# A change to a kernel

A Trainium2 kernel in raw Bass. Each change is traced through the code before it is run; then its result is given, and at the end why.

## The inputs

From the reference program:

~~~python
D_MODEL = 1024
BATCH = 1
SEQ = 256
DEPTH = 1
DA_GROUPS = ((128, 1), (512, 4), (2048, 16))
DA_HEADS = 4
DA_HEAD_DIM = 128
DA_WIDTH = DA_HEADS * DA_HEAD_DIM
DA_BLOCK = 128
GLA_HEADS = 4
GLA_KEY_DIM = D_MODEL // 2
GLA_VALUE_DIM = D_MODEL
GLA_DK = GLA_KEY_DIM // GLA_HEADS
GLA_DV = GLA_VALUE_DIM // GLA_HEADS
GLA_GATE_RANK = 16
GLA_GATE_NORMALIZER = 16.0
GLA_CHUNK = 64
N_EXPERTS = 32
TOP_K = 4
D_FF = D_MODEL
SWIGLU_ALPHA = 1.702
SWIGLU_LIMIT = 7.0
MOE_BLOCK = 128
RMS_EPS = 1e-5
NEG_INF = -1e30
IN_SPLITS = (3 * len(DA_GROUPS) * DA_WIDTH, GLA_KEY_DIM, GLA_KEY_DIM, GLA_VALUE_DIM,
             GLA_VALUE_DIM, GLA_GATE_RANK, 2 * D_MODEL)
IN_WIDTH = sum(IN_SPLITS)
IN_OFFSETS = tuple(sum(IN_SPLITS[:i + 1]) for i in range(len(IN_SPLITS) - 1))
kernel_name = "hybrid_dilated_gla_moe_block"
_drawn_inputs = setup_inputs
def setup_inputs(seed: int = 0) -> dict:
    key = jax.random.key(seed)
    ks = jax.random.split(key, 17)
    f32 = jnp.float32
    def nrm(k, shape, fan_in):
        return jax.random.normal(k, shape, f32) * (fan_in ** -0.5)
    def gain(k, shape):
        return 1.0 + 0.02 * jax.random.normal(k, shape, f32)
    def small(k, shape, scale):
        return scale * jax.random.normal(k, shape, f32)
    return {
        'x': jax.random.normal(ks[0], (BATCH, SEQ, D_MODEL), f32),
        'ln1_w': gain(ks[1], (DEPTH, D_MODEL)),
        'w_in': nrm(ks[2], (DEPTH, D_MODEL, IN_WIDTH), D_MODEL),
        'w_gk2': nrm(ks[3], (DEPTH, GLA_GATE_RANK, GLA_KEY_DIM), GLA_GATE_RANK),
        'b_gk2': small(ks[4], (DEPTH, GLA_KEY_DIM), 0.1),
        'gla_norm_w': gain(ks[5], (DEPTH, GLA_DV)),
        'w_proj_a': nrm(ks[6], (DEPTH, DA_WIDTH, D_MODEL), DA_WIDTH),
        'w_proj_b': nrm(ks[7], (DEPTH, GLA_VALUE_DIM, D_MODEL), GLA_VALUE_DIM),
        'w_out': nrm(ks[8], (DEPTH, D_MODEL, D_MODEL), D_MODEL),
        'ln2_w': gain(ks[9], (DEPTH, D_MODEL)),
        'w_router': nrm(ks[10], (DEPTH, D_MODEL, N_EXPERTS), D_MODEL),
        'b_router': small(ks[11], (DEPTH, N_EXPERTS), 0.01),
        'w_up': nrm(ks[12], (DEPTH, N_EXPERTS, D_MODEL, 2 * D_FF), D_MODEL),
        'b_up': small(ks[13], (DEPTH, N_EXPERTS, 2 * D_FF), 0.02),
        'w_down': nrm(ks[14], (DEPTH, N_EXPERTS, D_FF, D_MODEL), D_FF),
        'b_down': small(ks[15], (DEPTH, N_EXPERTS, D_MODEL), 0.02),
        'lnf_w': gain(ks[16], (D_MODEL,)),
    }
def setup_inputs(seed=0):
    import zlib
    import numpy as np
    out = dict(_drawn_inputs(seed))
    spreads = {}
    factors = {'b_up': 5.306, 'b_down': 6.133, 'lnf_w': 2.859}
    for name, (base, spread) in spreads.items():
        noise = np.random.default_rng([zlib.crc32(name.encode()), seed]).standard_normal(out[name].shape)
        drawn = base * np.exp(spread * noise) if base else spread * noise
        out[name] = __import__('jax').numpy.asarray(drawn.astype(out[name].dtype))
    for name, factor in factors.items():
        out[name] = (out[name] * factor).astype(out[name].dtype)
    return out
~~~

## The kernel

This version passes the check below. Parts that the changes do not touch are left out, as marked.

~~~python
from contextlib import ExitStack
import concourse.bass as bass
from concourse import mybir
ALU = mybir.AluOpType
ACT = mybir.ActivationFunctionType
AX_X = mybir.AxisListType.X
F32 = mybir.dt.float32
F32R = mybir.dt.float32r
BF16 = mybir.dt.bfloat16
I32 = mybir.dt.int32
P = 128
D = 1024
SEQ = 256
TT = SEQ // P
KT = D // P
GROUPS = ((128, 1), (512, 4), (2048, 16))
NG = len(GROUPS)
NH = 4
DK = 128
DV = 256
# ... lines 21 to 23 left out
E = 32
TOPK = 4
CAP = 64
EPS = 1e-5
# ... lines 28 to 30 left out
PIECES = 3
CHUNK = 4096
RING = 6
QKV_CHUNKS = 3 * NG
C_GQ, C_GK, C_GV, C_GOG, C_MERGE, C_PA, C_PB, C_WO, DENSE = 9, 10, 11, 13, 15, 19, 20, 22, 24
UNITS = 2 * DENSE
PROJ_UNITS = 2 * C_PA
U_PA, U_PB, U_WO = 2 * C_PA, 2 * C_PB, 2 * C_WO
NATURAL = tuple(c for c in range(DENSE) if (c < QKV_CHUNKS and c % 3 == 2) or C_GV <= c < C_MERGE or c >= C_WO)
HALF = CHUNK // 2
DENSE_RING = 2
SPLITS = 3
UNROLL = 4
TURNS = E // UNROLL
UP_CHUNKS, DOWN_CHUNKS = 4, 2
# ... lines 46 to 51 left out
NEXT = MAX_ROUNDS * E
# ... lines 53 to 55 left out
def layer(nc, x, ln1_w, w_in, w_gk2, b_gk2, gla_norm_w, w_proj_a, w_proj_b, w_out,
          ln2_w, w_router, b_router, w_up, b_up, w_down, b_down, lnf_w, out):
    ctx = ExitStack()
    with ctx:
        def sb(name, shape, dt=F32):
            return ctx.enter_context(nc.sbuf_tensor(name, shape, dt))
        def sem(name):
            return ctx.enter_context(nc.semaphore(name))
        ring = sb("ring", [P, RING, CHUNK])
# ... lines 65 to 68 left out
        h_sb = sb("h_sb", [P, TT, D])
        xnT = sb("xnT", [P, KT, SEQ])
        arena = sb("arena", [P, 19712])
        arena_at = nc.sbuf_base - 19712 * 4
        QK0, V0, MERGE0, TMP0, STATE0 = 0, 6144, 0, 4096, 8192
        G0, T0 = 9216, 15360
        def at(offset, count):
            return arena[:, offset:offset + count]
# ... lines 77 to 80 left out
        mergeT = at(MERGE0, 4096).rearrange("p (m t) -> p m t", m=16)
# ... lines 82 to 84 left out
        q_edge = at(TMP0 + 2560, 512).rearrange("p (h t) -> p h t", h=NH)
        state = at(STATE0, 1024).rearrange("p (h e) -> p h e", h=NH)
        gqT = at(G0, 1024)
# ... lines 88 to 99 stand in the diff
        dist = at(T0, 384).bitcast(I32)
        dmod = at(T0 + 384, 384).bitcast(I32)
        pick_i = at(T0 + 768, NEXT).bitcast(I32)
# ... lines 103 to 107 left out
        xs2p = at(0, 3072).bitcast(BF16).rearrange("p (n t c) -> p n t c", n=PIECES, t=TT)
        xs2 = at(TMP0, 2048).rearrange("p (t c) -> p t c", t=TT)
        xres = [at(TMP0 + 2048, D), at(G0 + 4096, D)]
# ... lines 111 to 115 left out
        xin = moe(1024).rearrange("p (b k s) -> p b k s", b=2, k=KT)
        glu_c, sig_c, lin_c, act_c, actT = (moe(512) for _ in range(5))
        sel_g = moe(2 * TT * CAP).rearrange("p (t s) -> p t s", t=TT)
        def moe_r(name, shape, count):
# ... lines 120 to 125 stand in the diff
        gates = at(G0 + 5440, TT * NEXT).rearrange("p (t n) -> p t n", t=TT)
        selT_f = at(G0 + 5760, SEQ)
        masks = sb("masks", [P, NG, 384], BF16)
        ident = sb("ident", [P, P])
        before = sb("before", [P, P], BF16)
        ones = sb("ones", [P, P], BF16)
        causal = sb("causal", [P, P], I32)
        slot_no = sb("slot_no", [P, P])
        pick = sb("pick", [P, NEXT])
        vec_r = sb("vec_r", [KT + NH, P])
        vecT = sb("vecT", [P, 2 * KT + NH])
        ln2P = sb("ln2P", [P, KT])
# ... lines 138 to 140 left out
        router_b = sb("router_b", [P, E])
        gla_w = sb("gla_w", [P, DV])
        lnf = at(G0 + 4096, 1024)
# ... lines 144 to 150 stand in the diff
        a_sum = sb("a_sum", [P, 2])
        a_inv = sb("a_inv", [P, 2])
# ... lines 153 to 155 left out
        logit = sb("logit", [P, TT, E])
        top8 = sb("top8", [P, TT, 8])
        over = sb("over", [P, TT, E])
        tied = sb("tied", [P, TT, E])
        n_over = sb("n_over", [P, TT])
        n_tied = sb("n_tied", [P, TT, E])
        taken = sb("taken", [P, TT, E])
        taken_b = sb("taken_b", [P, TT, E], BF16)
        gate = sb("gate", [P, TT, E])
        gsum = sb("gsum", [P, TT])
        ginv = sb("ginv", [P, TT])
        place1 = sb("place1", [P, TT, E])
        most = sb("most", [1, 4])
# ... lines 169 to 171 left out
        pickL = sb("pickL", [P, UNROLL, CAP], BF16)
        ones64 = sb("ones64", [P, CAP])
        ps = [ctx.enter_context(nc.psum_tensor(f"ps{i}", [P, 512], F32)) for i in range(8)]
# ... lines 175 to 177 left out
        ln2P_in = sem("ln2P_in")
        x_in = [sem(f"x_in{t}") for t in range(TT)]
        first_half_in, last_part_in, ln1_in = sem("first_half_in"), sem("last_part_in"), sem("ln1_in")
        vec_in, glr_in, gk2_in, bias_in, router_in, glaw_in, lnf_in = (
            sem(n) for n in ("vec_in", "glr_in", "gk2_in", "bias_in", "router_in", "glaw_in", "lnf_in"))
        ident_ok, dist_ok, const_ok, mask_ok = (sem(n) for n in ("ident_ok", "dist_ok", "const_ok", "mask_ok"))
# ... lines 184 to 186 left out
        w_high_ok, w_low_ok, x_high_ok, x_low_ok = (
            sem(n) for n in ("w_high_ok", "w_low_ok", "x_high_ok", "x_low_ok"))
        proj_done, proj_out, tile_done = sem("proj_done"), sem("proj_out"), sem("tile_done")
        oa_high_ok, oa_low_ok, ob_low_ok, mixed_low_ok = (
# ... lines 191 to 193 left out
        glr_ps, glr_ok, z_ps, gl_abs, gl_log, gl_cum, gl_e, gl_diff, gl_ops = (
            sem(n) for n in ("glr_ps", "glr_ok", "z_ps", "gl_abs", "gl_log", "gl_cum", "gl_e", "gl_diff", "gl_ops"))
        att_zero, att_ps, kT_ps, att_ok, kn_ok, upd_ps, state_ok, o_ps, o_out = (
            sem(n) for n in ("att_zero", "att_ps", "kT_ps", "att_ok", "kn_ok", "upd_ps", "state_ok",
                             "o_ps", "o_out"))
        sig_ok, o_ssq, o_root, o_norm, obT_ps, obT_ok = (
            sem(n) for n in ("sig_ok", "o_ssq", "o_root", "o_norm", "obT_ps", "obT_ok"))
        h2_ok, h2_ssq, h2_root, h2_rstd, xs2_ok, x2T_ps, x2T_ok = (
            sem(n) for n in ("h2_ok", "h2_ssq", "h2_root", "h2_rstd", "xs2_ok",
                             "x2T_ps", "x2T_ok"))
# ... lines 204 to 209 stand in the diff
        sel_g_ok = sem("sel_g_ok")
        sel_ok, pick_ok, xin_ps, xin_ok, selT_ps, selT_out, selT_ok = (
            sem(n) for n in ("sel_ok", "pick_ok", "xin_ps", "xin_ok", "selT_ps", "selT_out", "selT_ok"))
        glu_ok, sig_done, act_ok, actT_ps, actT_ok = (
            sem(n) for n in ("glu_ok", "sig_done", "act_ok", "actT_ps", "actT_ok"))
        y_out, y_ok, scat_ps, scat_ok = (sem(n) for n in ("y_out", "y_ok", "scat_ps", "scat_ok"))
        last_ssq, last_root, stored = sem("last_ssq"), sem("last_root"), sem("stored")
        last_rstd, out_ok = sem("last_rstd"), [sem(f"out_ok{t}") for t in range(TT)]
        dve_step, dve_turn, act_step = (sem(n) for n in ("dve_step", "dve_turn", "act_step"))
# ... lines 219 to 233 left out
        def half_chunk(u):
            c = u // 2
            tiles = 4 if c == C_PA else KT
# ... lines 237 to 239 left out
            cols = HALF // tiles
            return w[:, :, (u % 2) * cols:(u % 2) * cols + cols]
        def split_w(u, part):
            tiles = 4 if u // 2 == C_PA or u // 2 in NATURAL else KT
            return w_split[:, u % SPLITS, part, :].rearrange("p (k n) -> p k n", k=tiles)
# ... lines 245 to 253 stand in the diff
              .then_inc(chunk_in[n % PLACES], 16)
        def load_down(sp, e, d, n):
            rows = w_down[0, bass.ds(e, 1), d * 512:d * 512 + 512, :]
# ... lines 257 to 263 left out
        def _(sp):
            sp.dma_start(h_sb[:, 0, :], x[0, 0:P, :]).then_inc(x_in[0], 16)
            def small_loads():
# ... lines 267 to 276 left out
                sp.dma_start(ln2P[:, :].rearrange("p (c s) -> p c s", s=2),
                             ln2_w[0].rearrange("(c p s) -> p c s", p=P, s=2)).then_inc(ln2P_in, 16)
            for c in range(DENSE):
                if c == DENSE_RING:
                    small_loads()
                if c >= DENSE_RING:
                    sp.wait_ge(w_low_ok, 2 * (c - DENSE_RING + 1))
                dst = ring[:, c % DENSE_RING, :].rearrange("p (k n) -> p k n", k=4 if c == C_PA else KT)
                if c == 0:
                    sp.dma_start(dst[:, :, 0:256], dense_src(0)[:, :, 0:256]).then_inc(first_half_in, 16)
# ... lines 287 to 304 stand in the diff
                    load_up(sp, e, c, n + c)
            def down_chunks(e, base, n):
                for d in range(DOWN_CHUNKS):
                    sp.wait_ge(chunk_used, base + (n + d - PLACES + 1))
# ... lines 309 to 338 left out
        def _(pool):
# ... lines 340 to 346 left out
            pool.iota(slot_no[:, :], [[0, 2], [1, CAP]], base=0, channel_multiplier=0,
                      allow_small_or_imprecise_dtypes=True).then_inc(const_ok, 1)
            pool.memset(ones[:, :], 1.0).then_inc(const_ok, 1)
            pool.memset(before[:, :], 1.0).then_inc(const_ok, 1)
            pool.memset(causal[:, :], 1).then_inc(const_ok, 1)
            pool.memset(ones64[:, :], 1.0).then_inc(const_ok, 1)
            pool.wait_ge(const_ok, 5)
            pool.memset(bias_p[PIECES * E:P, :], 0.0).then_inc(const_ok, 1)
            pool.wait_ge(const_ok, 6)
            pool.affine_select(out=before[:, :], in_=before[:, :], compare_op=ALU.is_gt, fill=0.0, base=0,
                               pattern=[[1, P]], channel_multiplier=-1).then_inc(const_ok, 1)
# ... lines 358 to 364 stand in the diff
                    m = masks[:, g, cols]
                    pool.affine_select(out=m, in_=m, compare_op=ALU.is_ge, fill=NEG, base=base,
                                       pattern=[[-1, n]], channel_multiplier=1).then_inc(mask_ok, 1)
            pool.wait_ge(mask_ok, 1 + 2 * NG)
            m = masks[:, 0, P:384]
            pool.affine_select(out=m, in_=m, compare_op=ALU.is_ge, fill=NEG, base=GROUPS[0][0] - P,
                               pattern=[[1, SEQ]], channel_multiplier=-1).then_inc(mask_ok, 1)
            pool.wait_ge(at_o, NH)
            pool.memset(resets, 1.0).then_inc(resets_ok, 1)
            pool.wait_ge(resets_ok, 1)
# ... lines 375 to 387 stand in the diff
            act.dma_start(ln1_r, ln1_w[0].rearrange("(k p) -> k p", p=P)).then_inc(ln1_in, 16)
            act.wait_ge(eps_ok, 1)
# ... lines 390 to 406 left out
            for n in range(4):
                t, j = n // 2, n % 2
                act.wait_ge(xT_ok, n + 1)
                part = (slice(4 * j, 4 * j + 4), slice(t * P, t * P + P))
# ... lines 411 to 482 left out
            for u in range(UNITS):
# ... lines 484 to 514 left out
                if u == S_OBT:
                    for j, bank in enumerate((3, 4, 5, 2)):
                        act.wait_ge(obT_ps, j + 1)
                        act.activation(ob_high[:, 2 * j:2 * j + 2, :],
                                       ps[bank][:, :].rearrange("p (k t) -> p k t", k=2), ACT.Copy).then_inc(obT_ok, 1)
# ... lines 520 to 544 stand in the diff
            act.wait_ge(turns_ok, 1)
            last_turn = act.value_load(turns_i[0:1, 0:1], min_val=TURNS - 1, max_val=TURNS * MAX_ROUNDS - 1)
            def one_hot_out(n1, par):
# ... lines 548 to 582 left out
        def _(dve):
            steps = [0]
            def then(ins):
                steps[0] += 1
                ins.then_inc(dve_step, 1)
                dve.wait_ge(dve_step, steps[0])
# ... lines 589 to 622 left out
            def prepare(u):
# ... lines 624 to 644 left out
                    dve.tensor_copy(bias_p[E:2 * E, :], tmp_b)
                if u == 8:
# ... lines 647 to 694 stand in the diff
                    dve.wait_ge(mask_ok, 2 + 2 * NG)
                dve.wait_ge(at_score, h + 1)
# ... lines 697 to 746 left out
            for u in range(UNITS):
                if U_PB <= u < U_WO:
                    n = u - U_PB
                    m = 2 * n
                    part = mergeT[:, KT + m:KT + m + 2, :]
# ... lines 752 to 761 stand in the diff
                if u >= S_ATT and u < S_ATT + 2 * NH:
                    h, odd = (u - S_ATT) // 2, (u - S_ATT) % 2
# ... lines 764 to 801 left out
                if u == S_GLA + 2:
                    dve.wait_ge(o_out, 4)
                    for t in range(TT):
                        for h in range(NH):
                            o = g_o[:, t, h * DV:h * DV + DV]
                            n = NH * t + h
                            squares = at(TMP0 + 2048 + n * DV, DV)
# ... lines 809 to 833 left out
                if U_PA <= u < U_PB:
                    dve.wait_ge(proj_done, u + 1)
                    dve.wait_ge(proj_out, PROJ_UNITS)
                    for n in (2 * (u - U_PA), 2 * (u - U_PA) + 1):
# ... lines 838 to 861 stand in the diff
                    dve.tensor_scalar(sel[:, t, :], slot_no[:, 0:CAP], slots[:, t, bass.ds(n, 1)], None,
                                      ALU.is_equal).then_inc(sel_ok, 1)
            def choose_gated(n):
# ... lines 865 to 889 stand in the diff
                then(dve.scalar_tensor_tensor(out=most[:, r:r + 1],
                                              in0=most[:, 0:1], scalar=float(CAP * r), in1=most[:, r - 1:r],
                                              op0=ALU.is_gt, op1=ALU.add))
            rounds = most[:, MAX_ROUNDS - 1:MAX_ROUNDS]
# ... lines 894 to 904 stand in the diff
            then(ins)
            last_turn = dve.value_load(turns_i[0:1, 0:1], min_val=TURNS - 1, max_val=TURNS * MAX_ROUNDS - 1)
            def add_scattered(q, n4q):
                dve.wait_ge(scat_ps, n4q)
                part = h_sb[:, q // 2, (q % 2) * 512:(q % 2) * 512 + 512]
                dve.tensor_tensor(part, ps[6 + q % 2][:, :], part, ALU.add).then_inc(scat_ok, 1)
# ... lines 911 to 977 left out
        def _(pe):
            def mm(dst, lhsT, rhs, start, stop):
                return pe.matmul(dst, lhsT, rhs, start=start, stop=stop, skip_group_check=True)
# ... lines 981 to 993 left out
            def product(dst, lhsT, rhs, first, last):
                mm(dst, lhsT[1], rhs[0], first, False)
                mm(dst, lhsT[0], rhs[1], False, False)
                return mm(dst, lhsT[0], rhs[0], False, last)
# ... lines 998 to 1021 left out
            def branch_a(u):
# ... lines 1023 to 1033 left out
                ins.then_inc(proj_done, 1)
            def branch_b(u):
                pe.wait_ge(w_low_ok, u + 1)
                pe.wait_ge(ob_low_ok, 4)
                for m in range(2):
                    dst = ps[B_BANK[u - U_PB]][:, m * SEQ:m * SEQ + SEQ]
                    for k in range(KT):
# ... lines 1041 to 1059 stand in the diff
                for g in range(NG):
                    mm(ps[3][:, g * P:g * P + P], qkT[:, 0, g, h, 0:P], qkT[:, 1, g, h, 0:P], True, True)
                for g in range(NG):
# ... lines 1063 to 1085 left out
            def gla_scores(t):
                for h in range(NH):
                    cols = slice(h * SEQ + t * P, h * SEQ + t * P + P)
# ... lines 1089 to 1107 left out
            for u in range(PROJ_UNITS):
# ... lines 1109 to 1153 left out
                if u == S_OBT:
                    pe.wait_ge(o_norm, TT * NH)
                    for j, bank in enumerate((3, 4, 5, 2)):
                        for n in range(4):
                            k, t = 2 * j + n // 2, n % 2
                            ins = pe.transpose(ps[bank][:, n * P:n * P + P], g_o[:, t, k * P:k * P + P], ident[:, :])
# ... lines 1160 to 1198 stand in the diff
            def gather():
                for k in range(KT):
                    for n in range(PIECES * TT):
                        ins = mm(ps[4][:, k * CAP:k * CAP + CAP], xs2p[:, n // TT, n % TT, k * P:k * P + P],
                                 sel[:, n % TT, :], n == 0, n == PIECES * TT - 1)
                ins.then_inc(xin_ps, 1)
            def one_hot_transposed(n_gated):
                pe.wait_ge(sel_g_ok, n_gated)
# ... lines 1207 to 1216 stand in the diff
                for piece in range(2):
                    for half in range(2):
                        rows = slice(half * CAP, half * CAP + CAP)
# ... lines 1220 to 1225 left out
            def bias(bank, n, first):
                for half in range(2):
                    mm(half_bank(bank, half), pickL[:, n, :],
# ... lines 1229 to 1239 stand in the diff
                            for half in range(2):
                                col = (2 * s + side) * D + half * 512
                                ins = mm(half_bank(side, half), xin[:, m % 2, 2 * c + s, :], w[:, col:col + 512],
                                         False, c == UP_CHUNKS - 1 and s == 1)
                    ins.then_inc(chunk_used, 1)
            def down(i, u, last):
                first = down_end(u, last) - DOWN_CHUNKS
# ... lines 1247 to 1259 left out
            def expert_pe(i, u, last=False, last_pair=False):
# ... lines 1261 to 1267 left out
                if not last:
                    pe.wait_ge(xin_ok, at_n(2))
                    pe.wait_ge(pick_ok, at_n(3))
                    up(i, u + 1, up_end(u) - UP_CHUNKS)
                pe.wait_ge(y_ok, at_n(1))
# ... lines 1273 to 1287 stand in the diff
            with pe.Fori(0, last_turn) as i:
                for u in range(UNROLL):
# ... lines 1290 to 1292 left out
            pe.wait_ge(y_ok, last_turn * UNROLL + (UNROLL + 1))
            pe.wait_ge(selT_ok, last_turn * UNROLL + (UNROLL + 1))
# ... lines 1295 to 1313 left out
~~~

## The check

Each version is built for the chip and then run in the instruction-level simulator with its race detector on. The run must end, and the outputs must be finite and agree with the reference within bounds. A version can fail by a data race, a semaphore race, a deadlock, NaN or inf, wrong values, a read of memory that it has not written, or a refusal by the build. The simulator fills memory that was never written with NaN and refuses most reads of bytes that still belong to an earlier tile. The race detector takes semaphore waits and drains, with what follows from them, as order. Queue order serves between TensorE's matmuls and transposes, except in the row-tile case below; on another engine it does not order a compute instruction's write after an earlier compute instruction's read, whatever the distance. It also counts as data races, when nothing orders them, two engines on one PSUM bank and 32-partition quadrant, reads included; two matmuls from different row tiles of one tiling mode into one bank and quadrant; and two Pool instructions in which different Q7 cores both read or both write the same 16 partitions, the cores being counted from each operand's start partition. A wait on an engine's compute instruction covers its earlier compute instructions. Most reads of SBUF or PSUM bytes last written under another tensor's name are refused, padding included.

## Change 1, to the kernel above

~~~diff
--- before.py
+++ after.py
@@ -88,12 +88,11 @@
         gkT = at(G0 + 1024, 1024)
         gv = at(G0 + 2048, 2048).rearrange("p (t c) -> p t c", t=TT)
         gog = at(G0 + 4096, 2048).rearrange("p (t c) -> p t c", t=TT)
-        mixedT = at(G0 + 2048, 2048).rearrange("p (k t) -> p k t", k=KT)
-        oa_split = nc.alloc_sbuf_tensor_at("oa_split", [P, 2, NH, SEQ], F32R, offset=arena_at + 4 * (G0 + 4096))
-        ob_high = nc.alloc_sbuf_tensor_at("ob_high", [P, KT, SEQ], F32R, offset=arena_at + 4 * (TMP0 + 2048))
-        ob_low = nc.alloc_sbuf_tensor_at("ob_low", [P, KT, SEQ], F32R, offset=arena_at + 4 * G0)
-        mixed_low = nc.alloc_sbuf_tensor_at("mixed_low", [P, KT, SEQ], F32R, offset=arena_at + 4 * TMP0)
-        mixed_high = nc.alloc_sbuf_tensor_at("mixed_high", [P, KT, SEQ], F32R, offset=arena_at + 4 * T0)
+        oa_split = nc.alloc_sbuf_tensor_at("oa_split", [P, 2, NH, SEQ], F32R, offset=arena_at + 4 * (TMP0 + 2048))
+        ob_high = nc.alloc_sbuf_tensor_at("ob_high", [P, KT, SEQ], F32R, offset=arena_at + 4 * (G0 + 4096))
+        ob_low = nc.alloc_sbuf_tensor_at("ob_low", [P, KT, SEQ], F32R, offset=arena_at + 4 * TMP0)
+        mixed_high = nc.alloc_sbuf_tensor_at("mixed_high", [P, KT, SEQ], F32R, offset=arena_at + 4 * MERGE0)
+        mixed_low = nc.alloc_sbuf_tensor_at("mixed_low", [P, KT, SEQ], F32R, offset=arena_at + 4 * (MERGE0 + 2048))
         bias_f = arena[0:E, G0:G0 + 3 * D]
         prob = at(T0, 1152).rearrange("p (g c) -> p g c", g=NG)
         probT = at(T0 + 1152, 1152).rearrange("p (g b q) -> p g b q", g=NG, b=3)
@@ -120,6 +119,7 @@
             place[0] += count
             assert place[0] <= G0
             return nc.alloc_sbuf_tensor_at(name, shape, F32R, offset=arena_at + 4 * (place[0] - count))
+        sel0 = sel_g[:, :, 0:CAP]
         selT = moe_r("selT", [P, 2, SEQ], 2 * SEQ)
         y_split = moe_r("y_split", [P, 2, 512], 1024)
         slots = at(G0 + 5120, TT * NEXT).rearrange("p (t n) -> p t n", t=TT)
@@ -144,7 +144,9 @@
         bias_p = sb("bias_p", [P, 3 * D], BF16)
         epsc = sb("epsc", [P, 1])
         ssq = sb("ssq", [P, 2])
-        ssq4 = sb("ssq4", [P, TT, 2])
+        ssq4 = sb("ssq4", [P, TT, 3])
+        warm = sb("warm", [P, 2])
+        slot_no1 = sb("slot_no1", [P, CAP])
         rstd = sb("rstd", [P, 2])
         a_max = sb("a_max", [P, 3])
         a_neg = sb("a_neg", [P, 2])
@@ -204,6 +206,8 @@
         hi_ok, mid_ok = sem("hi_ok"), sem("mid_ok")
         low_ok = [sem(f"low_ok{t}") for t in range(TT)]
         res_ok = [sem(f"res_ok{t}") for t in range(TT)]
+        wo_half, part_ok, sel0_ok, xin_half_ps, xin_half_ok, warmed = (
+            sem(n) for n in ("wo_half", "part_ok", "sel0_ok", "xin_half_ps", "xin_half_ok", "warmed"))
         lg_ps, lg_shift, lg_exp, taken_ok, count_ps, turns_ok = (
             sem(n) for n in ("lg_ps", "lg_shift", "lg_exp", "taken_ok", "count_ps", "turns_ok"))
         resets_ok, ssq4_ok = sem("resets_ok"), sem("ssq4_ok")
@@ -245,9 +249,10 @@
         def tiles_done(c):
             return NATURAL.index(c) + 1
         O_BANK = ((5, 2), (6, 7))
+        SHARE = ((0, 0, 512), (1, 0, 512), (0, 512, 512), (1, 512, 256), (1, 768, 256))
         A_BANK, B_BANK, WO_BANK = (6, 7, 0, 1), (2, 3, 4, 5), (6, 7, 0, 1)
-        chunk_at = [ring[:, 2, :], at(G0, CHUNK), ring[:, 0, :], ring[:, 1, :], ring[:, 3, :], ring[:, 4, :],
-                    ring[:, 5, :], at(T0, CHUNK)]
+        chunk_at = [at(T0, CHUNK), at(G0, CHUNK), ring[:, 2, :], ring[:, 0, :], ring[:, 1, :], ring[:, 3, :],
+                    ring[:, 4, :], ring[:, 5, :]]
         def load_up(sp, e, c, n):
             rows = w_up[0, bass.ds(e, 1), c * 256:c * 256 + 256, :]
             sp.dma_start(chunk_at[n % PLACES], rows.rearrange("e (p s) n -> p (e s n)", s=2))\
@@ -287,18 +292,21 @@
                     sp.dma_start(dst[:, :, 256:512], dense_src(0)[:, :, 256:512]).then_inc(slot_loaded[0], 16)
                     continue
                 sp.dma_start(dst, dense_src(c)).then_inc(slot_loaded[c % DENSE_RING], 16)
-            sp.wait_ge(proj_done, PROJ_UNITS)
-            load_up(sp, 0, 0, 0)
-            sp.wait_ge(proj_done, U_WO)
-            sp.wait_ge(mixed_low_ok, 4)
-            load_up(sp, 0, 1, 1)
-            for j in range(DENSE_RING):
-                sp.wait_ge(w_low_ok, 2 * (DENSE - DENSE_RING + j + 1))
-                load_up(sp, 0, 2 + j, 2 + j)
+                if c == C_PB + 1:
+                    sp.wait_ge(obT_ps, 4)
+                    sp.wait_ge(oa_low_ok, 1)
+                    load_up(sp, 0, 0, 0)
+                    load_up(sp, 0, 1, 1)
+                if c == C_WO:
+                    sp.wait_ge(proj_done, PROJ_UNITS)
+                    load_up(sp, 0, 2, 2)
+            sp.wait_ge(w_low_ok, 2 * (DENSE - DENSE_RING + 1))
+            load_up(sp, 0, 3, 3)
+            sp.wait_ge(w_low_ok, 2 * (DENSE - DENSE_RING + 2))
+            load_up(sp, 1, 0, UP_CHUNKS)
             for n in range(SPLITS):
                 sp.wait_ge(proj_done, UNITS - SPLITS + n + 1)
-                load_up(sp, 1, n, UP_CHUNKS + n)
-            load_up(sp, 1, 3, UP_CHUNKS + 3)
+                load_up(sp, 1, 1 + n, UP_CHUNKS + 1 + n)
             def up_chunks(e, base, n):
                 for c in range(UP_CHUNKS):
                     sp.wait_ge(chunk_used, base + (n + c - PLACES + 1))
@@ -358,7 +366,9 @@
             pool.affine_select(out=causal[:, :], in_=causal[:, :], compare_op=ALU.is_ge, fill=0, base=0,
                                pattern=[[1, P]], channel_multiplier=-1).then_inc(const_ok, 1)
             pool.memset(decay[:, :, :, :], 1.0).then_inc(const_ok, 1)
-            pool.wait_ge(const_ok, 9)
+            pool.iota(slot_no1[:, :], [[1, CAP]], base=1, channel_multiplier=0,
+                      allow_small_or_imprecise_dtypes=True).then_inc(const_ok, 1)
+            pool.wait_ge(const_ok, 10)
             pool.wait_ge(mask_ok, 1)
             for g in range(NG):
                 for cols, base, n in ((slice(0, P), 0, P), (slice(P, 384), P, SEQ)):
@@ -375,13 +385,9 @@
             pool.memset(resets.rearrange("p (a c) -> p a c", c=CH)[:, :, 0:1], 0.0).then_inc(resets_ok, 1)
             pool.wait_ge(z_ps, 1)
             pool.memset(attT[:, :, :], 0.0).then_inc(att_zero, 1)
-            pool.wait_ge(h2_ok, 4)
+            pool.wait_ge(proj_done, U_PB)
             pool.memset(selT[:, 1, :].bitcast(F32), 0.0).then_inc(selT_ok, 1)
             pool.memset(y_split[:, :, :].bitcast(F32), 0.0).then_inc(y_ok, 1)
-            pool.wait_ge(hi_ok, 2)
-            pool.tensor_tensor(xres[1], xs2[:, 1, :], xs2p[:, 0, 1, :], ALU.subtract).then_inc(res_ok[1], 1)
-            pool.wait_ge(mid_ok, 1)
-            pool.tensor_tensor(xs2p[:, 2, 0, :], xres[0], xs2p[:, 1, 0, :], ALU.subtract).then_inc(low_ok[0], 1)
         @block.scalar
         def _(act):
             act.dma_start(h_sb[:, 1, :], x[0, P:SEQ, :]).then_inc(x_in[1], 16)
@@ -520,25 +526,34 @@
                 if u == S_OBT - 1:
                     act.wait_ge(o_norm, TT * NH)
                     act.activation(oa_split[:, 0, :, :], oaT[:, :, :], ACT.Copy).then_inc(oa_high_ok, 1)
-            for n in range(2 * TT):
-                j, t = n // 2, n % 2
+            act.activation(warm[:, 0:1], epsc[:, 0:1], ACT.Sqrt).then_inc(warmed, 1)
+            def squares(n):
+                t, first, cols = SHARE[n]
                 act.wait_ge(h2_ok, n + 1)
-                act.activation(at(n * 512, 512), h_sb[:, t, j * 512:j * 512 + 512], ACT.Square,
-                               accum_out=ssq4[:, t, j:j + 1]).then_inc(ssq4_ok, 1)
+                act.activation(at(TMP0 + t * D + first, cols), h_sb[:, t, first:first + cols], ACT.Square,
+                               accum_out=ssq4[:, t, n // 2:n // 2 + 1]).then_inc(ssq4_ok, 1)
+            for n in range(3):
+                squares(n)
             act.wait_ge(h2_ssq, 1)
-            act.activation(rstd[:, :], ssq[:, :], ACT.Sqrt, bias=epsc[:, 0:1], scale=1.0 / D).then_inc(h2_root, 1)
-            act.wait_ge(h2_rstd, 1)
-            for t in range(TT):
+            act.activation(rstd[:, 0:1], ssq[:, 0:1], ACT.Sqrt, bias=epsc[:, 0:1], scale=1.0 / D).then_inc(h2_root, 1)
+            squares(3)
+            squares(4)
+            act.wait_ge(ssq4_ok, 5)
+            act.wait_ge(part_ok, 1)
+            act.activation(rstd[:, 1:2], ssq4[:, 1, 2:3], ACT.Sqrt, bias=ssq[:, 1:2], scale=1.0 / D).then_inc(h2_root, 1)
+            for t in range(TT):
+                act.wait_ge(h2_rstd, t + 1)
                 act.activation(xs2[:, t, :].rearrange("q (c s p) -> q c s p", c=4, s=2),
                                h_sb[:, t, :].rearrange("q (c p s) -> q c s p", c=4, s=2), ACT.Copy,
                                scale=rstd[:, t:t + 1]).then_inc(xs2_ok, 1)
                 act.wait_ge(xs2_ok, t + 1)
                 act.activation(xs2p[:, 0, t, :], xs2[:, t, :], ACT.Copy).then_inc(hi_ok, 1)
+            act.wait_ge(lg_shift, 1)
+            act.activation(gate[:, :, :], gate[:, :, :], ACT.Exp).then_inc(lg_exp, 1)
+            act.activation(warm[:, 1:2], epsc[:, 0:1], ACT.Sigmoid).then_inc(warmed, 1)
             for t in range(TT):
                 act.wait_ge(res_ok[t], 1)
                 act.activation(xs2p[:, 1, t, :], xres[t], ACT.Copy).then_inc(mid_ok, 1)
-            act.wait_ge(lg_shift, 1)
-            act.activation(gate[:, :, :], gate[:, :, :], ACT.Exp).then_inc(lg_exp, 1)
             for t in range(TT):
                 act.wait_ge(low_ok[t], 1)
             act.dma_start(lnf, lnf_w.rearrange("(a n) -> a n", a=1).broadcast_to([P, D])).then_inc(lnf_in, 16)
@@ -647,48 +662,54 @@
                     then(dve.tensor_tensor(bias_f, bias_f, tmp_b, ALU.subtract))
                 if u == 9:
                     dve.tensor_copy(bias_p[2 * E:3 * E, :], bias_f).then_inc(pick_ok, 1)
+            def share_T(n):
+                t, first, cols = SHARE[n]
+                at_col = 256 if n == 4 else 0
+                return t, first // P, cols // P, ps[B_BANK[min(n, 3)]][:, at_col:at_col + cols]
             def router_side(n):
-                j, t = n // 2, n % 2
+                t, k, tiles, bank = share_T(n)
                 dve.wait_ge(x2T_ps, n + 1)
-                dve.tensor_tensor(xnT[:, 4 * j:4 * j + 4, t * P:t * P + P],
-                                  ps[B_BANK[n]][:, :].rearrange("p (k t) -> p k t", k=4),
-                                  ln2T[:, 4 * j:4 * j + 4].unsqueeze(2).broadcast_to([P, 4, P]), ALU.mult)\
+                dve.tensor_tensor(xnT[:, k:k + tiles, t * P:t * P + P], bank.rearrange("p (k t) -> p k t", k=tiles),
+                                  ln2T[:, k:k + tiles].unsqueeze(2).broadcast_to([P, tiles, P]), ALU.mult)\
                    .then_inc(x2T_ok, 1)
             def residual(n):
-                j, t = n // 2, n % 2
+                t, first, cols = SHARE[n]
                 if t == 0:
-                    dve.wait_ge(tile_done, tiles_done(C_WO + j))
+                    dve.wait_ge(tile_done, tiles_done(C_WO + n // 2))
+                elif n == 3:
+                    dve.wait_ge(wo_half, 1)
                 else:
-                    dve.wait_ge(proj_done, U_WO + 2 * j + 2)
-                part = h_sb[:, t, j * 512:j * 512 + 512]
-                dve.tensor_tensor(part, ps[WO_BANK[n]][:, :], part, ALU.add).then_inc(h2_ok, 1)
-            def top_four():
-                dve.wait_ge(lg_ps, 1)
-                dve.wait_ge(router_in, 32)
-                dve.wait_ge(h2_rstd, 1)
-                for t in range(TT):
-                    ins = dve.scalar_tensor_tensor(out=logit[:, t, :], in0=ps[6][:, t * E:t * E + E],
-                                                   scalar=rstd[:, t:t + 1], in1=router_b[:, :],
-                                                   op0=ALU.mult, op1=ALU.add)
-                then(ins)
-                for t in range(TT):
-                    ins = dve.max(top8[:, t, :], logit[:, t, :])
-                then(ins)
-                def nth(k):
-                    return top8[:, :, k:k + 1].broadcast_to([P, TT, E])
-                dve.tensor_tensor(over[:, :, :], logit[:, :, :], nth(TOPK - 1), ALU.is_gt)
-                dve.tensor_tensor(tied[:, :, :], logit[:, :, :], nth(TOPK - 1), ALU.is_equal)
-                then(dve.tensor_tensor(gate[:, :, :], logit[:, :, :], nth(0), ALU.subtract))
-                dve.sem_inc(lg_shift, 1)
-                then(dve.tensor_reduce(n_over[:, :], over[:, :, :], AX_X, ALU.add))
-                for t in range(TT):
-                    ins = dve.tensor_tensor_scan(n_tied[:, t, :], ones64[:, 0:E], tied[:, t, :], n_over[:, t:t + 1],
-                                                 ALU.mult, ALU.add)
-                then(ins)
-                then(dve.scalar_tensor_tensor(out=taken[:, :, :], in0=n_tied[:, :, :], scalar=float(TOPK),
-                                              in1=tied[:, :, :], op0=ALU.is_le, op1=ALU.mult))
-                dve.tensor_tensor(taken_b[:, :, :], taken[:, :, :], over[:, :, :], ALU.add).then_inc(taken_ok, 1)
-                then(dve.tensor_tensor(taken[:, :, :], taken[:, :, :], over[:, :, :], ALU.add))
+                    dve.wait_ge(proj_done, U_WO + 2 if n == 1 else UNITS)
+                at_col = 256 if n == 4 else 0
+                part = h_sb[:, t, first:first + cols]
+                dve.tensor_tensor(part, ps[WO_BANK[min(n, 3)]][:, at_col:at_col + cols], part, ALU.add)\
+                   .then_inc(h2_ok, 1)
+            def top_four(t):
+                dve.wait_ge(lg_ps, t + 1)
+                then(dve.scalar_tensor_tensor(out=logit[:, t, :], in0=ps[6][:, t * E:t * E + E],
+                                              scalar=rstd[:, t:t + 1], in1=router_b[:, :],
+                                              op0=ALU.mult, op1=ALU.add))
+                then(dve.max(top8[:, t, :], logit[:, t, :]))
+                fourth = top8[:, t, TOPK - 1:TOPK]
+                dve.tensor_scalar(tied[:, t, :], logit[:, t, :], fourth, None, ALU.is_equal)
+                then(dve.tensor_scalar(over[:, t, :], logit[:, t, :], fourth, None, ALU.is_gt))
+                then(dve.tensor_reduce(n_over[:, t:t + 1], over[:, t, :], AX_X, ALU.add))
+                then(dve.tensor_tensor_scan(n_tied[:, t, :], ones64[:, 0:E], tied[:, t, :], n_over[:, t:t + 1],
+                                            ALU.mult, ALU.add))
+                then(dve.scalar_tensor_tensor(out=taken[:, t, :], in0=n_tied[:, t, :], scalar=float(TOPK),
+                                              in1=tied[:, t, :], op0=ALU.is_le, op1=ALU.mult))
+                dve.tensor_tensor(taken_b[:, t, :], taken[:, t, :], over[:, t, :], ALU.add).then_inc(taken_ok, 1)
+                then(dve.tensor_tensor(taken[:, t, :], taken[:, t, :], over[:, t, :], ALU.add))
+            def first_slots(t):
+                dve.wait_ge(count_ps, t + 1)
+                then(dve.scalar_tensor_tensor(out=place1[:, t, :], in0=ps[7][:, t * E:t * E + E],
+                                              scalar=1.0, in1=taken[:, t, :], op0=ALU.add, op1=ALU.mult))
+                dve.tensor_scalar(sel0[:, t, :], slot_no1[:, :], place1[:, t, 0:1], rstd[:, t:t + 1],
+                                  ALU.is_equal, ALU.mult).then_inc(sel0_ok, 1)
+            def inverse_root(t):
+                dve.wait_ge(h2_root, t + 1)
+                dve.reciprocal(rstd[:, t:t + 1], rstd[:, t:t + 1]).then_inc(h2_rstd, 1)
+                dve.wait_ge(h2_rstd, t + 1)
             scale = DK ** -0.5
             def scores(h):
                 if h == 0:
@@ -752,10 +773,10 @@
                     dve.wait_ge(proj_done, u + 1)
                     then(dve.tensor_tensor(part, part, ps[B_BANK[n]][:, :].rearrange("p (k t) -> p k t", k=2),
                                            ALU.mult))
-                    dve.tensor_tensor(mixed_high[:, m:m + 2, :], mergeT[:, m:m + 2, :], part, ALU.add)
-                    then(dve.tensor_tensor(mixedT[:, m:m + 2, :], mergeT[:, m:m + 2, :], part, ALU.add))
-                    dve.tensor_tensor(mixed_low[:, m:m + 2, :], mixedT[:, m:m + 2, :],
-                                      mixed_high[:, m:m + 2, :].bitcast(F32), ALU.subtract).then_inc(mixed_low_ok, 1)
+                    then(dve.tensor_tensor(part, mergeT[:, m:m + 2, :], part, ALU.add))
+                    then(dve.tensor_copy(mixed_high[:, m:m + 2, :], part))
+                    dve.tensor_tensor(mixed_low[:, m:m + 2, :], part, mixed_high[:, m:m + 2, :].bitcast(F32),
+                                      ALU.subtract).then_inc(mixed_low_ok, 1)
                 if u + SPLITS < UNITS:
                     w_low(u + SPLITS)
                 prepare(u)
@@ -838,24 +859,38 @@
                         part = mergeT[:, 2 * n:2 * n + 2, :]
                         then(dve.tensor_tensor(part, part, ps[A_BANK[n]][:, :].rearrange("p (k t) -> p k t", k=2),
                                                ALU.mult))
+            def choose_bias(n, par):
+                dve.tensor_scalar(pickL[:, par, :], ones64[:, :], pick[:, bass.ds(n, 1)], None, ALU.mult)\
+                   .then_inc(pick_ok, 1)
+            def gathered(par):
+                dve.tensor_tensor(xin[:, par, :, :], ps[4][:, :].rearrange("p (k s) -> p k s", k=KT),
+                                  ln2P[:, :].unsqueeze(2).broadcast_to([P, KT, CAP]), ALU.mult).then_inc(xin_ok, 1)
+            choose_bias(0, 0)
+            choose_bias(1, 1)
             residual(0)
             residual(1)
             router_side(0)
             router_side(1)
             residual(2)
+            router_side(2)
+            dve.wait_ge(ssq4_ok, 3)
+            dve.tensor_reduce(ssq[:, 0:1], ssq4[:, 0, 0:2], AX_X, ALU.add).then_inc(h2_ssq, 1)
             residual(3)
-            router_side(2)
-            dve.wait_ge(ssq4_ok, 2 * TT)
-            dve.tensor_reduce(ssq[:, :], ssq4[:, :, :], AX_X, ALU.add).then_inc(h2_ssq, 1)
-            dve.wait_ge(h2_root, 1)
-            dve.reciprocal(rstd[:, :], rstd[:, :]).then_inc(h2_rstd, 1)
+            inverse_root(0)
             router_side(3)
-            dve.wait_ge(hi_ok, 1)
-            dve.tensor_tensor(xres[0], xs2[:, 0, :], xs2p[:, 0, 0, :], ALU.subtract).then_inc(res_ok[0], 1)
-            top_four()
-            dve.wait_ge(count_ps, 1)
-            then(dve.scalar_tensor_tensor(out=place1[:, :, :], in0=ps[7][:, 0:TT * E].rearrange("p (t e) -> p t e", t=TT),
-                                          scalar=1.0, in1=taken[:, :, :], op0=ALU.add, op1=ALU.mult))
+            dve.wait_ge(router_in, 32)
+            dve.wait_ge(ssq4_ok, 4)
+            then(dve.tensor_reduce(ssq[:, 1:2], ssq4[:, 1, 0:2], AX_X, ALU.add))
+            dve.tensor_scalar(ssq[:, 1:2], ssq[:, 1:2], 1.0 / D, EPS, ALU.mult, ALU.add).then_inc(part_ok, 1)
+            top_four(0)
+            residual(4)
+            first_slots(0)
+            router_side(4)
+            inverse_root(1)
+            top_four(1)
+            first_slots(1)
+            dve.tensor_tensor(gate[:, :, :], logit[:, :, :], top8[:, :, 0:1].broadcast_to([P, TT, E]), ALU.subtract)\
+               .then_inc(lg_shift, 1)
             then(dve.tensor_scalar(slots[:, :, 0:E], place1[:, :, :], -1.0, None, ALU.add))
             def choose_slots(n):
                 for t in range(TT):
@@ -865,25 +900,31 @@
                 for t in range(TT):
                     dve.tensor_scalar(sel_g[:, t, :], slot_no[:, :], slots[:, t, bass.ds(n, 1)],
                                       gates[:, t, bass.ds(n, 1)], ALU.is_equal, ALU.mult).then_inc(sel_g_ok, 1)
-            def choose_bias(n, par):
-                dve.tensor_scalar(pickL[:, par, :], ones64[:, :], pick[:, bass.ds(n, 1)], None, ALU.mult)\
-                   .then_inc(pick_ok, 1)
-            def gathered(par):
-                dve.tensor_tensor(xin[:, par, :, :], ps[4][:, :].rearrange("p (k s) -> p k s", k=KT),
-                                  ln2P[:, :].unsqueeze(2).broadcast_to([P, KT, CAP]), ALU.mult).then_inc(xin_ok, 1)
             def one_hot_T(n1, par):
                 dve.wait_ge(selT_out, n1)
                 dve.tensor_scalar(selT[:, par, :], selT_f, 0.0, None, ALU.is_gt).then_inc(selT_ok, 1)
-            choose_slots(0)
-            dve.wait_ge(mid_ok, 2)
-            dve.tensor_tensor(xs2p[:, 2, 1, :], xres[1], xs2p[:, 1, 1, :], ALU.subtract).then_inc(low_ok[1], 1)
+            choose_slots(1)
+            dve.wait_ge(ln2P_in, 16)
+            for half, ready in enumerate((xin_half_ps, xin_ps)):
+                tiles = slice(half * 4, half * 4 + 4)
+                dve.wait_ge(ready, 1)
+                dve.tensor_tensor(xin[:, 0, tiles, :], ps[4][:, half * 256:half * 256 + 256]
+                                  .rearrange("p (k s) -> p k s", k=4),
+                                  ln2P[:, tiles].unsqueeze(2).broadcast_to([P, 4, CAP]), ALU.mult)\
+                   .then_inc((xin_half_ok, xin_ok)[half], 1)
+            for t in range(TT):
+                dve.wait_ge(hi_ok, t + 1)
+                dve.tensor_tensor(xres[t], xs2[:, t, :], xs2p[:, 0, t, :], ALU.subtract).then_inc(res_ok[t], 1)
+            for t in range(TT):
+                dve.wait_ge(mid_ok, t + 1)
+                dve.tensor_tensor(xs2p[:, 2, t, :], xres[t], xs2p[:, 1, t, :], ALU.subtract).then_inc(low_ok[t], 1)
             dve.wait_ge(lg_exp, 1)
             then(dve.tensor_tensor(gate[:, :, :], gate[:, :, :], taken[:, :, :], ALU.mult))
             then(dve.tensor_reduce(gsum[:, :], gate[:, :, :], AX_X, ALU.add))
             then(dve.reciprocal(ginv[:, :], gsum[:, :]))
             then(dve.tensor_tensor(gates[:, :, 0:E], gate[:, :, :], ginv[:, :].unsqueeze(2).broadcast_to([P, TT, E]),
                                    ALU.mult))
-            choose_bias(0, 0)
+            dve.wait_ge(count_ps, 3)
             then(dve.tensor_reduce(most[:, 0:1], ps[7][0:1, TT * E:TT * E + E], AX_X, ALU.max))
             then(dve.tensor_scalar(most[:, 1:2], most[:, 0:1], float(CAP), 1.0, ALU.is_gt, ALU.add))
             for r in range(2, MAX_ROUNDS):
@@ -894,11 +935,6 @@
             dve.tensor_scalar(turns_i[:, 0:1], rounds, float(TURNS), -1.0, ALU.mult, ALU.add)
             then(dve.tensor_copy(turns_i[:, 1:2], rounds))
             dve.sem_inc(turns_ok, 1)
-            dve.wait_ge(xin_ps, 1)
-            dve.wait_ge(ln2P_in, 16)
-            gathered(0)
-            choose_slots(1)
-            choose_bias(1, 1)
             for r in range(1, MAX_ROUNDS):
                 dve.tensor_copy(gates[:, :, r * E:r * E + E], gates[:, :, 0:E])
                 ins = dve.tensor_scalar(slots[:, :, r * E:r * E + E], place1[:, :, :], -1.0 - CAP * r, None, ALU.add)
@@ -1041,19 +1077,16 @@
                         ins = product(dst, [split_w(u, i)[:, k, m * P:m * P + P] for i in range(2)],
                                       [ob[:, k, :] for ob in (ob_high, ob_low)], k == 0, k == KT - 1)
                 ins.then_inc(proj_done, 1)
-            def mixers_out(u, t):
+            def mixers_out(u, t, cols=slice(0, 512)):
                 pe.wait_ge(w_low_ok, u + 1)
                 n = u - U_WO
                 pe.wait_ge(mixed_low_ok, 4 if n else 2)
                 for k in range(4):
                     kk = 4 * (n % 2) + k
-                    ins = product(ps[WO_BANK[n // 2 * 2 + t]][:, :],
+                    ins = product(ps[WO_BANK[n // 2 * 2 + t]][:, cols],
                                   [part[:, kk, t * P:t * P + P] for part in (mixed_high, mixed_low)],
-                                  [split_w(u, i)[:, k, :] for i in range(2)], kk == 0, kk == KT - 1)
-                if t == 1:
-                    ins.then_inc(proj_done, 1)
-                elif n % 2:
-                    ins.then_inc(tile_done, 1)
+                                  [split_w(u, i)[:, k, cols] for i in range(2)], kk == 0, kk == KT - 1)
+                return ins
             def at_scores(h):
                 if h == 0:
                     pe.wait_ge(proj_out, 2 * QKV_CHUNKS)
@@ -1160,39 +1193,57 @@
                         ins.then_inc(obT_ps, 1)
             def h_transposed(n):
                 pe.wait_ge(h2_ok, n + 1)
-                j, t = n // 2, n % 2
-                for m in range(4):
-                    k = 4 * j + m
-                    ins = pe.transpose(ps[B_BANK[n]][:, m * P:m * P + P], h_sb[:, t, k * P:k * P + P], ident[:, :])
+                t, first, cols = SHARE[n]
+                at_col = 256 if n == 4 else 0
+                for m in range(cols // P):
+                    ins = pe.transpose(ps[B_BANK[min(n, 3)]][:, at_col + m * P:at_col + m * P + P],
+                                       h_sb[:, t, first + m * P:first + m * P + P], ident[:, :])
                 ins.then_inc(x2T_ps, 1)
             def logits(n):
                 pe.wait_ge(x2T_ok, n + 1)
-                j, t = n // 2, n % 2
-                for k in range(4 * j, 4 * j + 4):
+                t, first, cols = SHARE[n]
+                for k in range(first // P, (first + cols) // P):
                     ins = mm(ps[6][:, t * E:t * E + E], xnT[:, k, t * P:t * P + P], router_w[:, k, :],
                              k == 0 and t == 0, k == KT - 1)
                 return ins
             for u in range(U_PA, U_WO):
                 (branch_a if u < U_PB else branch_b)(u)
+            def first_gather(t, tiles):
+                for k in tiles:
+                    first = (k // 2) * 2 * P + k % 2
+                    ins = mm(ps[4][:, k * CAP:k * CAP + CAP], h_sb[:, t, first:first + 2 * P - 1:2], sel0[:, t, :],
+                             t == 0, t == 1)
+                return ins
             for u in range(U_WO, UNITS - 1):
-                for t in range(TT):
-                    mixers_out(u, t)
+                ins = mixers_out(u, 0)
+                if (u - U_WO) % 2:
+                    ins.then_inc(tile_done, 1)
+                mixers_out(u, 1).then_inc(proj_done, 1)
             h_transposed(0)
             h_transposed(1)
-            mixers_out(UNITS - 1, 0)
+            mixers_out(UNITS - 1, 0).then_inc(tile_done, 1)
             pe.wait_ge(router_in, 32)
             logits(0)
+            h_transposed(2)
+            mixers_out(UNITS - 1, 1, slice(0, 256)).then_inc(wo_half, 1)
             logits(1)
-            mixers_out(UNITS - 1, 1)
-            h_transposed(2)
-            logits(2)
             h_transposed(3)
-            logits(3).then_inc(lg_ps, 1)
+            logits(2).then_inc(lg_ps, 1)
+            mixers_out(UNITS - 1, 1, slice(256, 512)).then_inc(proj_done, 1)
             pe.wait_ge(taken_ok, 1)
-            pe.wait_ge(const_ok, 9)
-            mm(ps[7][:, 0:E], before[:, :], taken_b[:, 0, :], True, True)
+            mm(ps[7][:, 0:E], before[:, :], taken_b[:, 0, :], True, True).then_inc(count_ps, 1)
+            logits(3)
+            h_transposed(4)
+            logits(4).then_inc(lg_ps, 1)
+            pe.wait_ge(sel0_ok, 1)
+            first_gather(0, range(0, 6))
+            pe.wait_ge(taken_ok, 2)
             mm(ps[7][:, E:2 * E], before[:, :], taken_b[:, 1, :], True, False)
-            mm(ps[7][:, E:2 * E], ones[:, :], taken_b[:, 0, :], False, True)
+            mm(ps[7][:, E:2 * E], ones[:, :], taken_b[:, 0, :], False, True).then_inc(count_ps, 1)
+            first_gather(0, range(6, KT))
+            pe.wait_ge(sel0_ok, 2)
+            first_gather(1, range(0, 4)).then_inc(xin_half_ps, 1)
+            first_gather(1, range(4, KT)).then_inc(xin_ps, 1)
             for t in range(TT):
                 ins = mm(ps[7][:, 2 * E:3 * E], ones[:, :], taken_b[:, t, :], t == 0, t == 1)
             ins.then_inc(count_ps, 1)
@@ -1207,10 +1258,6 @@
                 for t in range(TT):
                     ins = pe.transpose(ps[5][:, t * P:t * P + P], sel_g[:, t, :], ident[:, :])
                 ins.then_inc(selT_ps, 1)
-            pe.wait_ge(sel_ok, TT)
-            for t in range(TT):
-                pe.wait_ge(low_ok[t], 1)
-            gather()
             def scatter(n4, par, t):
                 if t:
                     pe.wait_ge(scat_ok, n4 + 2)
@@ -1229,11 +1276,13 @@
                        bias_p[:, first + half * 512:first + half * 512 + 512], True, False)
             def chunk_landed(i, n):
                 pe.wait_ge(chunk_in[n % PLACES], i * (16 * TURN_CHUNKS // PLACES) + 16 * (n // PLACES + 1))
-            def up(i, m, first):
+            def up(i, m, first, first_of_all=False):
                 bias(0, m % UNROLL, 0)
                 bias(1, m % UNROLL, D)
                 for c in range(UP_CHUNKS):
                     chunk_landed(i, first + c)
+                    if first_of_all and c == 2:
+                        pe.wait_ge(xin_ok, 1)
                     w = chunk_at[(first + c) % PLACES]
                     for s in range(2):
                         for side in range(2):
@@ -1273,15 +1322,17 @@
                 pe.wait_ge(selT_ok, at_n(1))
                 scatter(i * (4 * UNROLL) + 4 * u, (u + 1) % 2, 0)
                 if not last_pair:
-                    pe.wait_ge(sel_ok, i * (TT * UNROLL) + TT * (u + 3))
+                    pe.wait_ge(sel_ok, i * (TT * UNROLL) + TT * (u + 2))
                     gather()
                 one_hot_transposed(i * (TT * UNROLL) + TT * (u + 1))
                 scatter(i * (4 * UNROLL) + 4 * u, (u + 1) % 2, 1)
                 down(i, u, last)
-            pe.wait_ge(xin_ok, 1)
+            pe.wait_ge(xin_half_ok, 1)
             pe.wait_ge(pick_ok, 2)
-            up(0, 0, 0)
-            pe.wait_ge(sel_ok, 2 * TT)
+            up(0, 0, 0, first_of_all=True)
+            pe.wait_ge(sel_ok, TT)
+            for t in range(TT):
+                pe.wait_ge(low_ok[t], 1)
             gather()
             pe.wait_ge(turns_ok, 1)
             last_turn = pe.value_load(turns_i[0:1, 0:1], min_val=TURNS - 1, max_val=TURNS * MAX_ROUNDS - 1)
~~~

### Trace

1. Hunks in diff order.
- Aliases: `oa_split` to words 6144..8192, `ob_high` 13312..15360, `ob_low` 4096..6144, `mixed_high` 0..2048, `mixed_low` 2048..4096; `mixedT` goes.
- `sel0` is a view of `sel_g`; `ssq4` grows to 3 columns; `warm` and `slot_no1` are new.
- Six new semaphores.
- `SHARE` gives five shares; `chunk_at` is reordered.
- SP loads the first chunks earlier.
- Pool: iota `slot_no1`, `const_ok` 10; earlier memsets; two subtracts removed.
- ACT: squares by share, two roots, Exp moved before the mid pieces.
- DVE: routing per token tile, `sel0`, two-half `xin`, residual pieces later.
- PE: last `mixers_out` split by columns, `first_gather` into `ps[4]`, counts on `ps[7]`, `up` with `first_of_all`, `sel_ok` counts down by TT.

2. Is the in-place mix safe? `part` is `mergeT[:, KT+m:KT+m+2]`, words 2048+256m, the same bytes as `mixed_low[:, m:m+2]`. The add and the copy are both in `then(...)`, so each completes first. The last subtract reads `part` and writes the same elements. `mixed_high[:, m:m+2]` covers `mergeT[:, m:m+2]`, already read; later m use other words. No byte is later read under the arena name before it is rewritten under that name. Closed.

3. Moved splits. `ob_high` is written after `obT_ps`, which follows `o_norm`; `oa_split` high also waits `o_norm`. Where `g_o` and `oaT` lie is left out, so the early `ob_low` writes cannot be settled here; nothing printed shows a conflict.

4. SP order. After c=21 (`w_low_ok` 40) SP waits `obT_ps` 4 and `oa_low_ok` 1. `S_OBT` lies in PE's first 38 units, which need only chunks 0..18, so there is no cycle from it. `ring[0]` is loaded after `w_low_ok` 46 and `ring[1]` after 48; `ring[3..5]` after `proj_done` 46, 47, 48, matching `u % SPLITS` = 0, 1, 2 for units 45, 46, 47. Closed.

5. Constants. `slot_no1` is the tenth `const_ok`. Pool waits for 10 before the masks, and DVE waits `mask_ok` 2+2·3 in `scores`, so DVE has it, and PE gets `before` and `ones` through `taken_ok`. The removed PE wait is covered.

6. Does the new router chain cycle? DVE: residual 0, 1, sides 0, 1, residual 2, side 2, `ssq4_ok` 3, residual 3, `inverse_root(0)`, side 3, `top_four(0)`, residual 4. PE: transposes 0, 1; last unit t=0; logits 0; transpose 2; half; logits 1; transpose 3 (`h2_ok` 4); logits 2 with `lg_ps` 1; second half; `taken_ok` 1; count; logits 3; transpose 4. ACT gives `h2_root` 1 before it waits for `h2_ok` 4 and 5. Each wait is met by an earlier item. No deadlock.

7. Bank sharing in that chain.
- `ps[1]`: PE writes columns 0:256, then `wo_half`. DVE `residual(3)` reads them. PE writes 256:512 only after `h_transposed(3)` waited `h2_ok` 4. Ordered.
- `ps[5]`: `router_side(3)` reads 0:256; `h_transposed(4)` follows `logits(3)`, which waited `x2T_ok` 4. Ordered.
- `ps[6]`: DVE reads tile 0 after `lg_ps` 1; PE writes again in `logits(3)`, after `taken_ok` 1. Ordered.
- `ps[7]`: `first_slots(0)` reads before `top_four(1)`, whose `taken_ok` 2 gates the next write; the third count follows `sel0_ok` 2. Ordered.

8. Arena reuse after the mix. ACT writes `xs2p` piece 0 over `mixed_high` only after `squares(4)` waited `h2_ok` 5, hence `proj_done` 48. The squares at 4096..6144 follow branch B, and `ssq4_ok` 5 precedes `xs2` on the same bytes. If `sel0` shares bytes with `xres[0]`, DVE writes `xres` only after waiting `xin_ps`. Closed.

9. Operands. `h_sb[:, t, first:first + 2 * P - 1:2]` has 128 elements; for k=2c+s it starts at 256c+s, the order of `xs2`. The two pointer scalars of `sel0` have the same dtype, fp32, and the same dtype is what the Trainium skill (VectorE page) asks. `place1` holds count+1, compared with 1..64. Legal.

10. Is `ps[4]` ordered between the engines in the two-half evacuation? PE issues

`first_gather(1, range(0, 4)).then_inc(xin_half_ps, 1)`
`first_gather(1, range(4, KT)).then_inc(xin_ps, 1)`

with no wait between. The first writes `ps[4]` columns 0..255, the second columns 256..511. DVE runs `for half, ready in enumerate((xin_half_ps, xin_ps))`: at half 0 it waits `xin_half_ps` 1 and reads `ps[4][:, half * 256:half * 256 + 256]`, columns 0..255, all 128 partitions. The tensor is [P, 512] fp32, 2048 bytes per partition, exactly one bank. Once `xin_half_ps` is 1, PE goes straight on to matmuls for k=4..7 in that bank while DVE reads it. The columns are disjoint, but the Trainium skill on PSUM says to guard by bank and quadrant, not address, and the check counts such a pair as a race.

11. Does an indirect wait order them? Before the read, DVE waits `ln2P_in` 16, an SP load, then `xin_half_ps`; neither comes after the k=4..7 matmuls. PE's last wait before them is `sel0_ok` 2, incremented by DVE before `choose_slots(1)` and before the read. `xin_half_ok` is waited by PE only after those matmuls. Neither side waits for the other, so the pair is unordered on every schedule.

12. Are the sums in `ps[4]` right anyway? `mm(..., t == 0, t == 1)` sets start for every k of tile 0, in order 0..5, then 6..7; only then come the t=1 matmuls. The Trainium skill on PSUM states that a start matmul clears the written bits over the whole bank for its quadrants. After k=7 only columns 448..511 keep their bits. The t=1 matmuls for k=0..6 find clear bits and overwrite, so tile 0's tokens lose seven of eight feature blocks in expert 0's input. The passing `gather` finishes each k before the next start, and `logits` starts only at `k == 0 and t == 0`; `first_gather` does neither. This is a second, finite error.

13. Remaining counts. `choose_slots(0)` is gone, and PE waits `TT` and `TT * (u + 2)`, consistent. `pick_ok` and `xin_ps` keep their totals. `first_of_all` waits `xin_ok` 1 before chunk c=2, and c covers k=2c, 2c+1, so the first half serves c=0, 1. Closed.

14. Weighing. Two faults stand: the same-bank overlap of step 10, unordered on any schedule, and the lost partial sums of step 12, seen only when the outputs are compared. The detector meets the overlap during the run, at DVE's half-0 read of `ps[4]`. The forecast is a data race by PSUM bank conflict, with wrong values behind it.

Verdict before the run: it fails with a data race (chance of passing: 3 in 100).

### Result

The version failed with a data race.

~~~text
PsumBankConflict: PSUM bank conflict (core 0): DVE READ(ps4) and the earlier PE WRITE(ps4) both use PSUM bank 4, partitions 0-31, and nothing orders them: the earlier instruction is PE instruction #2101 and engine DVE is only synchronized with PE instructions through #2097.
Prior Instruction I-4607 :  PE Matmult out=[dt.float32@ps4_set+448:[[512, 128], [1, 64]]] in=[dt.float32@arena_set+6784:[[19712, 128], [1, 64]], dt.float32@h_sb_set+1793:[[2048, 128], [2, 128]]] start_tensor_calc=False stop_tensor_calc=True tile_size=(128, 128) tile_position=(0, 0)  update:S[xin_ps]++1
Current Instruction I-1704 : DVE TensorTensor wait:S[xin_half_ps]>=1 out=[dt.float32@arena_set+3072:[[19712, 128], [1, 256]]] in=[dt.float32@ps4_set:[[512, 128], [1, 256]], dt.float32@ln2P_set:[[8, 128], [1, 4], [0, 64]]] op=AluOpType.mult  update:S[xin_half_ok]++1
~~~

## Trying a fix

Step 10: DVE I-1704's half-0 read meets PE #2101, I-4607 (k=7, column 448); its `xin_half_ps` wait reaches only #2097, four matmuls earlier. PE must wait for `xin_half_ok` before k=4..7. Step 12's start flags also need mending, since all eight blocks share the bank.

~~~diff
--- before.py
+++ after.py
@@ -1213,5 +1213,5 @@
                     first = (k // 2) * 2 * P + k % 2
                     ins = mm(ps[4][:, k * CAP:k * CAP + CAP], h_sb[:, t, first:first + 2 * P - 1:2], sel0[:, t, :],
-                             t == 0, t == 1)
+                             t == 0 and k == 0, t == 1)
                 return ins
             for u in range(U_WO, UNITS - 1):
@@ -1244,4 +1244,5 @@
             pe.wait_ge(sel0_ok, 2)
             first_gather(1, range(0, 4)).then_inc(xin_half_ps, 1)
+            pe.wait_ge(xin_half_ok, 1)
             first_gather(1, range(4, KT)).then_inc(xin_ps, 1)
             for t in range(TT):
~~~

PE now enters k=4..7 only after DVE's half-0 read, and `xin_ps` gates half 1. DVE needs `count_ps` 2 and `xin_half_ps` 1 before that read, both already given, so no cycle forms. One start at k=0 clears the bank; later tile-0 blocks overwrite and tile 1 adds. No semaphore total changes. The remaining risk is a later fault in left-out loop waits or aliases, such as the early `ob_low` writes; a pass is likely. Chance of passing: 83 in 100.

The patched version passed the check.

The patched version passed, though it was not run on a chip. The wait cures the bank conflict; the start-flag edit was not tested alone. "PE must wait for `xin_half_ok` before k=4..7" is too broad: tile 0's k=4..7 matmuls still run earlier, and a second bank would also serve. Given up is the overlap of tile 1's last four blocks with DVE's half-0 read. `up` can still start before `xin_ok`.

## Why change 1 failed

The rule is the one that the Trainium skill's PSUM page and the check share: accesses by two engines are kept apart by bank and quadrant, so disjoint columns do not help. In the earlier kernel one `xin_ps`, after the whole gather, preceded the read. On a chip an overlap raises `PSUM_COLLISION` and colliding reads mostly return wrong data, so harm is real there, though no chip run was made.

The trace in hindsight. Steps 10 and 11 decided it, and both hold. Step 12's second fault follows from the code and the PSUM page, but no run showed it by itself. The patched version starts only at `t == 0 and k == 0`, as `logits` does, so the other blocks of tile 0 overwrite cleared bits and tile 1 adds to all eight. Step 3 rested on left-out lines, and step 4's reuse of `ring[3..5]` on the unprinted `w_split` placement; the patched version leaves both as they were and passed.

To carry over. When a PSUM evacuation is split so that an engine reads the first part while TensorE still has the rest to write, check that the parts lie in different banks or different 32-partition quadrants, or that TensorE's remaining writes are ordered after the read. When matmul groups in one bank and quadrant are reordered so that several are open together in disjoint columns, check that no matmul sets start there while another group is open, and that the written bits were cleared by the first matmul's start, or the columns set to zero beforehand.
